# A change to a kernel

A Trainium2 kernel in raw Bass. Each change is traced through the code before it is run; then its result is given, and at the end why.

## The inputs

From the reference program:

~~~python
D_MODEL = 1024
BATCH = 1
SEQ = 1024
DEPTH = 1
N_MIXERS = 2
N_HGRN_LAYERS = (DEPTH + N_MIXERS - 1) // N_MIXERS
N_ATTN_LAYERS = (DEPTH - 1 + N_MIXERS - 1) // N_MIXERS
HGRN_HEAD_DIM = 128
HGRN_HEADS = D_MODEL // HGRN_HEAD_DIM
HGRN_CHUNK = 64
ATTN_HEADS = 16
ATTN_HEAD_DIM = D_MODEL // ATTN_HEADS
DILATED_GROUPS = ((128, 1), (512, 4), (2048, 16))
N_GROUPS = len(DILATED_GROUPS)
ATTN_BLOCK = 128
MLP_HIDDEN = 4 * D_MODEL
NORM_EPS = 1e-6
MIX_WIDTH = D_MODEL
CONV_WIDTH = MIX_WIDTH // 2
CONV_GROUPS = 8
CONV_K = 3
RET_WIDTH = MIX_WIDTH - CONV_WIDTH
RET_HEADS = 4
RET_HEAD_DIM = RET_WIDTH // RET_HEADS
RET_CHUNK = 128
ROPE_BASE = 10000.0
D_FF = 4 * D_MODEL
IN_COLS = 3 * CONV_WIDTH + 4 * RET_WIDTH
_drawn_inputs = setup_inputs
def setup_inputs(seed=0):
    out = dict(first_inputs(seed))
    for name, value in second_inputs(seed + 1).items():
        if name != "x":
            out[name + "_2"] = value
    return out
def setup_inputs(seed=0):
    import zlib
    import numpy as np
    out = dict(_drawn_inputs(seed))
    spreads = {}
    factors = {'hgrn_out_norm': 3.254, 'ret_norm_g_2': 3.215, 'norm_mlp': 2.721, 'conv_norm_g_2': 2.883}
    for name, (base, spread) in spreads.items():
        noise = np.random.default_rng([zlib.crc32(name.encode()), seed]).standard_normal(out[name].shape)
        drawn = base * np.exp(spread * noise) if base else spread * noise
        out[name] = __import__('jax').numpy.asarray(drawn.astype(out[name].dtype))
    for name, factor in factors.items():
        out[name] = (out[name] * factor).astype(out[name].dtype)
    return out
~~~

## The kernel

This version passes the check below. Parts that the changes do not touch are left out, as marked.

~~~python
from contextlib import ExitStack
import numpy as np
import concourse.bass as bass
from concourse import mybir
ALU = mybir.AluOpType
ACT = mybir.ActivationFunctionType
F32 = mybir.dt.float32
F32R = mybir.dt.float32r
U8 = mybir.dt.uint8
P = 128
D = 1024
S = 1024
KT = D // P
HALF = 512
NH = S // HALF
BLK = 128
NB = S // BLK
EPS = 1e-6
FF = 4 * D
FG = FF // D
# ... lines 21 to 34 left out
UNITS = U_MLP2 + FG * 2 * KT
HG_ORDER = ("L3", "L4", "L5", "L6", "L7", "v", "k", "back", "kv", "T", "o", "L0", "L1", "L2")
HG_OPEN = {0: ("L0", "L1", "L2"), 1: tuple(x for x in HG_ORDER if x != "back"),
# ... lines 38 to 40 left out
T_HGRN = T_NORM0 + 2
# ... lines 42 to 48 left out
T_NORM4 = T_NORM3 + 2
C_DECAY, C_XI = 0, BLK
C_ZETA, C_CHUNK = 0, 1
def hgrn_step(n, name):
    order = HG_OPEN.get(n, HG_ORDER) if isinstance(n, int) else HG_ORDER
    at = order.index(name)
    if isinstance(n, int):
        first = {0: T_HGRN, 1: T_HGRN + len(HG_OPEN[0])}.get(n, T_HGRN2 + len(HG_ORDER) * (n - 2))
        return first + at, (first + at) % 2
    return n * len(HG_ORDER) + (T_HGRN2 - 2 * len(HG_ORDER) + at), (T_HGRN2 + at) % 2
def ret_step(n, name):
    at = RET_ORDER.index(name)
    pair = at % 2
# ... lines 62 to 70 left out
def build(nc, stream, x_t, gains, conv_w, lower_bound, head_rows, head_scalars, rope, ident_in, ones_in, masks_in, out_t):
    with ExitStack() as ctx:
# ... lines 73 to 83 left out
        def sem(name):
            return ctx.enter_context(nc.semaphore(name))
        KB = 1024
        at_x, at_r0, at_r1 = room(32 * KB), room(64 * KB), room(64 * KB)
        x_res = place("x_res", [P, KT, S], at=at_x)
        x_in = place("x_in", [P, KT, S], at=at_x)
        hi = [place(f"operand{r}_hi", [P, KT, S], F32R, at=a) for r, a in enumerate((at_r0, at_r1))]
        lo = [place(f"operand{r}_lo", [P, KT, S], F32R, at=a + 32 * KB) for r, a in enumerate((at_r0, at_r1))]
        w_raw = place("w_raw", [P, 2, KT, P])
        w_hi = place("w_hi", [P, 2, KT, P], F32R)
        w_lo = place("w_lo", [P, 2, KT, P], F32R)
        inv_rms = place("inv_rms", [P, S])
        at_sum = room(4 * KB + 64)
        sq_sum = place("sq_sum", [P, NH, HALF], at=at_sum)
# ... lines 98 to 100 left out
        work = place("work", [P, 4, HALF], at=at_work)
# ... lines 102 to 108 left out
        ident = place("ident", [P, P])
        ones = place("ones", [P, 3])
        gain = place("gain", [P, 9, KT])
        lb = place("lb", [P, 5, KT])
        cw = place("cw", [P, 3, CONV_TILES])
        tok_rms = place("tok_rms", [P, 2, NB, 2])
        G_MIX1, G_MLP1, G_MIX2, G_MLP2, G_FINAL, G_OUT1, G_OUT2, G_END1, G_END1_MIX2 = range(9)
# ... lines 116 to 148 left out
        prod_ps = ctx.enter_context(nc.psum_tensor("prod_ps", [P, 4, HALF], F32))
        side_ps = ctx.enter_context(nc.psum_tensor("side_ps", [P, 2, S], F32))
# ... lines 151 to 155 left out
        prod = sem("prod")
        evac = sem("evac")
        side_done = sem("side_done")
        side_taken = sem("side_taken")
# ... lines 160 to 163 left out
        x_landed = [[sem(f"x{half}_landed{k}") for k in range(KT)] for half in range(NH)]
# ... lines 165 to 167 left out
        sq_ready = sem("sq_ready")
        norm_sum = sem("norm_sum")
        var_ready = sem("var_ready")
        root_ready = sem("root_ready")
        sq_added = sem("sq_added")
        h_high = sem("h_high")
        h_ready = sem("h_ready")
        q_sig, gates, g_sig = sem("q_sig"), sem("gates"), sem("g_sig")
        qk_ready = sem("qk_ready")
        level_mixed = sem("level_mixed")
        level_fed = sem("level_fed")
        rms_paired = sem("rms_paired")
        rms_widened = sem("rms_widened")
        states_ready = sem("states_ready")
        o_kept = sem("o_kept")
        o_normed = sem("o_normed")
        o_squared = sem("o_squared")
        v_t_ready = sem("v_t_ready")
# ... lines 186 to 198 stand in the diff
            def load_unit(u, slot):
                sp.dma_start(w_raw[:, slot], stream[bass.ds(u, 1)].rearrange("u p k m -> (u p) k m")
                             ).then_inc(w_landed[slot], 16)
            def load_units(first, end):
                with sp.Fori(first // 2, end // 2) as i:
                    for slot in range(2):
                        sp.wait_ge(w_split, i * 2 + (slot - 1))
                        load_unit(i * 2 + slot, slot)
            load_unit(0, 0)
            for half in range(NH):
                for k in range(KT):
                    tok = slice(half * HALF, (half + 1) * HALF)
                    sp.dma_start(x_in[:, k, tok], x_t[k, :, tok]).then_inc(x_landed[half][k], 16)
                    if half == 0 and k == 3:
                        load_unit(1, 1)
            sp.dma_start(ones[:], ones_in).then_inc(tables_in, 16)
            sp.dma_start(ident[:], ident_in).then_inc(tables_in, 16)
            sp.dma_start(masks_f32[:], masks_in).then_inc(tables_in, 16)
            load_units(2, U_OUT1 - 2)
            sp.wait_ge(heads_done, 1)
            for k in range(KT):
                u = U_OUT1 - 2 + k
                sp.wait_ge(w_split, u - 1)
# ... lines 222 to 233 stand in the diff
                pool.wait_ge(w_landed[slot], (u - slot) * 8 + 16)
                if not (isinstance(u, int) and u < 2):
                    pool.wait_ge(prod, u * 2 - 2)
                pool.sem_inc(high_begun, 1)
                nc.gpsimd.tensor_copy(w_hi[:, slot], w_raw[:, slot]).then_inc(high_made, 1)
                pool.wait_ge(high_made, u + 1)
                for part in range(4):
                    ks = slice(part * KT // 4, (part + 1) * KT // 4)
                    low = nc.gpsimd.tensor_tensor(w_lo[:, slot, ks], w_raw[:, slot, ks],
                                                  w_hi[:, slot, ks].bitcast(F32), ALU.subtract)
                low.then_inc(w_split, 1)
            def split_after_late_start(u, slot, seen):
                pool.wait_ge(w_landed[slot], (u - slot) * 8 + 16)
                pool.wait_ge(tiles_used, seen)
                early, last = slice(0, KT - 1), slice(KT - 1, KT)
                nc.gpsimd.tensor_copy(w_hi[:, slot, early], w_raw[:, slot, early])
                pool.drain()
                nc.gpsimd.tensor_tensor(w_lo[:, slot, early], w_raw[:, slot, early],
                                        w_hi[:, slot, early].bitcast(F32), ALU.subtract)
                pool.wait_ge(prod, u * 2 - 2)
                nc.gpsimd.tensor_copy(w_hi[:, slot, last], w_raw[:, slot, last]).then_inc(high_made, 1)
                pool.drain()
                nc.gpsimd.tensor_tensor(w_lo[:, slot, last], w_raw[:, slot, last],
                                        w_hi[:, slot, last].bitcast(F32), ALU.subtract).then_inc(w_split, 1)
            def split_units(first, end):
                with pool.Fori(first // 2, end // 2) as i:
                    for slot in range(2):
                        split_unit(i * 2 + slot, slot)
            split_unit(0, 0)
            split_unit(1, 1)
            split_units(2, U_OUT1 + 2)
            split_after_late_start(U_OUT1 + 2, 0, 1)
            split_after_late_start(U_OUT1 + 3, 1, 2)
            split_units(U_OUT1 + 4, U_OUT2 + 2)
# ... lines 268 to 273 stand in the diff
                if half == 0:
                    pe.wait_ge(w_split, u + 1)
                if not (isinstance(u, int) and u < 2):
                    pe.wait_ge(evac, u * 2 + (half - 3))
            def tiles(slot, half, region, ks, count=None):
                bank = 2 * slot + half
                act = slice(half * HALF, (half + 1) * HALF)
                for k in ks:
                    if count is not None:
                        pe.wait_ge(*count(k, half))
                    w_h, w_l = w_hi[:, slot, k], w_lo[:, slot, k]
                    a_h, a_l = hi[region][:, k, act], lo[region][:, k, act]
                    nc.tensor.matmul(prod_ps[:, bank], w_h, a_h, start=(k == 0), stop=False)
                    nc.tensor.matmul(prod_ps[:, bank], w_h, a_l, start=False, stop=False)
                    last = nc.tensor.matmul(prod_ps[:, bank], w_l, a_h, start=False, stop=(k == KT - 1))
                return last
            def product(u, slot, half, region, count=None, mid=None):
                begin(u, slot, half)
                tiles(slot, half, region, range(KT // 2), count)
                if mid is not None:
                    mid()
                tiles(slot, half, region, range(KT // 2, KT), count).then_inc(prod, 1)
            def by_tile_then_half(ready, before):
                return lambda k, half: (ready, before + (2 * k + half + 1))
            def late_start(u, region, count, after):
                for b in range(4):
                    begin(u + b // 2, b // 2, b % 2)
                    last = tiles(b // 2, b % 2, region, range(KT - 1), count)
                    if b % 2:
                        last.then_inc(tiles_used, 1)
                    for step in after[b]:
                        step()
                for b in range(4):
                    tiles(b // 2, b % 2, region, [KT - 1], count).then_inc(prod, 1)
            def units(u0, pairs, region, first=0):
                with pe.Fori(first, pairs) as j:
                    for slot in range(2):
                        for half in range(NH):
                            product(j * 2 + (u0 + slot), slot, half, region)
            def all_taken(t):
                if not (isinstance(t, int) and t < 1):
                    pe.wait_ge(side_taken, t)
            def one_back(t):
                if not (isinstance(t, int) and t < 2):
                    pe.wait_ge(side_taken, t - 1)
            def blocks_128(pair, lhs, rhs, n=NB):
                for c in range(n):
                    mm = nc.tensor.matmul(side_ps[:, pair, c * BLK:(c + 1) * BLK], lhs(c), rhs(c),
                                          start=True, stop=True)
                mm.then_inc(side_done, 1)
            def turn(pair, src, chunks=range(NB)):
                for c in chunks:
                    mm = nc.tensor.transpose(side_ps[:, pair, c * BLK:(c + 1) * BLK],
                                             src[:, c * BLK:(c + 1) * BLK], ident[:])
                mm.then_inc(side_done, 1)
            def outputs(pair, v, scores, state, q):
                for c in range(NB):
                    dst = side_ps[:, pair, c * BLK:(c + 1) * BLK]
                    mm = nc.tensor.matmul(dst, scores[:, c], v[:, c], start=True, stop=(c == 0))
                    if c > 0:
                        mm = nc.tensor.matmul(dst, q[:, c * BLK:(c + 1) * BLK], state[:, c],
                                              start=False, stop=True)
                mm.then_inc(side_done, 1)
            def sums(pair, squares, groups=slice(0, 1), chunks=range(NB)):
                n = groups.stop - groups.start
                for c in chunks:
                    mm = nc.tensor.matmul(side_ps[:, pair, c * n:(c + 1) * n], squares[:, c * BLK:(c + 1) * BLK],
                                          ones[:, groups], start=True, stop=True)
                mm.then_inc(side_done, 1)
            def spread(pair, which=0, wide=None, chunks=range(NB)):
                for c in chunks:
                    src = tok_rms[:, which, c, 0:1].to_broadcast([P, P]) if wide is None else wide[:, c]
                    mm = nc.tensor.transpose(side_ps[:, pair, c * BLK:(c + 1) * BLK], src, ident[:])
                mm.then_inc(side_done, 1)
            flat_sum = sq_sum[:].rearrange("p h t -> p (h t)")
            flat_sum_g = sq_sum_g[:].rearrange("p h t -> p (h t)")
            def norm_sums(t, count, total=flat_sum, chunks=range(NB)):
                all_taken(t)
                pe.wait_ge(norm_sum, count)
                sums(t % 2, total, chunks=chunks)
            def norm_spread(t, roots, which=0, chunks=range(NB)):
                all_taken(t)
                pe.wait_ge(root_ready, roots)
                spread(t % 2, which, chunks=chunks)
# ... lines 358 to 364 left out
            def hgrn_iteration(n, par, mid_start=False):
# ... lines 366 to 369 left out
                def level(number, h, b):
                    t, pair = hgrn_step(n, f"L{number}")
# ... lines 372 to 379 left out
                    for j in range(NB // 2):
# ... lines 381 to 383 left out
                        mm = nc.tensor.matmul(side_ps[:, pair, j * BLK:(j + 1) * BLK], h_mix[:, j], moving,
                                              start=True, stop=True)
                    mm.then_inc(side_done, 1)
                def older_levels(number):
                    return lambda: attend and level(number, head, prev)
                def level7_and_v():
                    if attend:
                        level(7, head, prev)
                        t, pair = hgrn_step(n, "v")
# ... lines 393 to 395 left out
                def turn_k_and_back():
                    if attend:
                        t, pair = hgrn_step(n, "k")
# ... lines 399 to 401 left out
                    if older:
                        t, pair = hgrn_step(n, "back")
# ... lines 404 to 406 left out
                def chunk_kv():
                    if attend:
                        t, pair = hgrn_step(n, "kv")
                        all_taken(t)
                        blocks_128(pair, lambda c: h_k_t[:, c], lambda c: h_v[:, c], NB - 1)
                def turn_scores():
                    if attend:
                        t, pair = hgrn_step(n, "T")
                        one_back(t)
                        turn(pair, h_s[:].rearrange("p c t -> p (c t)"), range(1, NB, 2))
                def out():
                    if attend:
                        t, pair = hgrn_step(n, "o")
# ... lines 420 to 439 left out
            tiles(0, 0, 0, range(KT), x_count).then_inc(prod, 1)
            begin(1, 1, 0)
            tiles(1, 0, 0, range(KT))
            tiles(0, 1, 0, range(KT), x_count).then_inc(prod, 1)
# ... lines 444 to 447 left out
            tiles(1, 1, 0, range(KT // 2, KT)).then_inc(prod, 2)
# ... lines 449 to 486 left out
            def ret_old(n, name):
                t, pair = ret_step(n, name)
# ... lines 489 to 500 left out
            def ret_new(n, name):
                t, pair = ret_step(n, name)
# ... lines 503 to 513 left out
            def ret_iteration(n, par, first=False):
# ... lines 515 to 532 left out
                product(u + 2, s0, 1, 0, mid=None if first else lambda: ret_old(n - 1, "back"))
# ... lines 534 to 540 left out
            product(U_G2, 0, 0, 0, mid=lambda: ret_old(last_head, "v"))
            ret_old(last_head, "kv")
            product(U_G2, 0, 1, 0)
            ret_old(last_head, "o")
            product(U_G2 + 1, 1, 0, 0)
            product(U_G2 + 1, 1, 1, 0)
            product(U_G2 + 2, 0, 0, 0)
            ret_old(last_head, "back")
            product(U_G2 + 2, 0, 1, 0)
            for half in range(NH):
                product(U_G2 + 3, 1, half, 0)
            def conv_sums(j):
                t = T_CONV + 2 * j
                all_taken(t)
                pe.wait_ge(o_squared, HEADS1 + HEADS2 + 1 + j)
                sums(t % 2, o_sq, slice(1, 3))
            def conv_spread(j):
                t = T_CONV + 2 * j + 1
                all_taken(t)
                pe.wait_ge(rms_widened, j + 1)
                spread(t % 2, wide=wide_rms)
            for j in range(CONV_TILES):
                for part in range(3):
                    u = U_CONV + 3 * j + part
                    product(u, u % 2, 0, 0)
                    if j and part == 1:
                        conv_spread(j - 1)
                    product(u, u % 2, 1, 0, mid=(lambda: conv_sums(j - 1)) if j and part == 0 else None)
            late_start(U_OUT2, 1, by_tile_then_half(u_ready, 64),
                       [[], [lambda: conv_sums(CONV_TILES - 1)], [lambda: conv_spread(CONV_TILES - 1)], []])
# ... lines 571 to 587 stand in the diff
                return slice(half * HALF, (half + 1) * HALF)
            def bank(slot, half):
                return prod_ps[:, 2 * slot + half]
            def wait_prod(u, half):
                dve.wait_ge(prod, u * 2 + (half + 1))
            def taken_step(t, pair):
                dve.wait_ge(side_done, t + 1)
                return side_ps[:, pair]
            def factor(t, chunks=slice(0, NB)):
                nc.vector.tensor_scalar(one_norm[:, chunks], taken_step(t, t % 2)[:, chunks], 1.0 / D, EPS,
                                        ALU.mult, ALU.add).then_inc(side_taken, 1)
                dve.drain()
                nc.vector.reciprocal(one_norm[:, chunks], one_norm[:, chunks]).then_inc(var_ready, 1)
            def take_norm(t):
                factor(t)
                nc.vector.tensor_copy(inv_rms[:], taken_step(t + 1, (t + 1) % 2)).then_inc(side_taken, 1)
                dve.drain()
            def scaled(dst, u, slot, half):
                wait_prod(u, half)
                nc.vector.tensor_tensor(dst, bank(slot, half), inv_rms[:, tokens(half)], ALU.mult
                                        ).then_inc(evac, 1)
            nc.vector.memset(sq_sum[:], 0.0)
            dve.wait_ge(gains_in, 16)
            def add_squares(half, slot, total, count):
                dve.wait_ge(sq_ready, count)
                return nc.vector.tensor_tensor(total[:, half], total[:, half], work[:, slot], ALU.add)
            def low_part(src, m, half, region, gain_row, count):
                dve.wait_ge(u_high, count)
                nc.vector.scalar_tensor_tensor(
                    lo[region][:, m, tokens(half)], src[:, m, tokens(half)], gain[:, gain_row, m:m + 1],
                    hi[region][:, m, tokens(half)].bitcast(F32), ALU.mult, ALU.subtract
                ).then_inc(u_ready, 1)
            for half in range(NH):
                for k in range(KT):
# ... lines 622 to 627 left out
                    add_squares(half, n % 4, sq_sum, n + 1).then_inc(sq_added, 1)
            dve.drain()
            dve.sem_inc(norm_sum, 1)
# ... lines 631 to 641 left out
            nc.vector.tensor_copy(inv_rms[:], taken_step(T_NORM0 + 1, (T_NORM0 + 1) % 2)).then_inc(side_taken, 1)
# ... lines 643 to 660 left out
            def norm_factor(count):
# ... lines 662 to 667 left out
                nc.vector.reciprocal(one_norm, one_norm).then_inc(var_ready, 1)
            def normed(roots):
                dve.wait_ge(root_ready, roots)
# ... lines 671 to 673 left out
            def hgrn_iteration(n, par):
# ... lines 675 to 679 left out
                def take(name):
                    return taken_step(*hgrn_step(n, name))
# ... lines 682 to 697 left out
                def level(b, number):
                    scores = take(f"L{number}").rearrange("p (c t) -> p c t", c=NB)
                    grow(b, number)
                    if number == 0:
                        nc.vector.tensor_tensor(h_s[:], scores, ident[:].unsqueeze(1).to_broadcast(
                            [P, NB, BLK]), ALU.mult).then_inc(side_taken, 1)
                    else:
                        h, pairs = 1 << (number - 1), BLK >> number
                        for odd in range(2):
# ... lines 707 to 711 left out
                            last = nc.vector.copy_predicated(
                                kept, mask.to_broadcast([P, NB // 2, pairs, h]),
                                new.rearrange("p j (n h) -> p j n h", h=h))
                        last.then_inc(side_taken, 1)
# ... lines 716 to 749 left out
                if attend:
                    nc.vector.tensor_copy(h_v[:].rearrange("p c v -> p (c v)"), take("v")).then_inc(side_taken, 1)
                group(2)
                third(1)
                if attend:
                    nc.vector.tensor_copy(h_k_t[:].rearrange("p c k -> p (c k)"), take("k")
                                          ).then_inc(side_taken, 1)
                if older:
                    o_at = ho[:, n - 2] if static else ho[:, bass.ds(n - 2, 1)].rearrange("p a s -> p (a s)")
                    nc.vector.tensor_copy(o_at, take("back")).then_inc(side_taken, 1)
                second(2)
                if attend:
                    kv = take("kv").rearrange("p (c v) -> p c v", c=NB)
                    nc.vector.tensor_copy(h_state[:, 1], kv[:, 0])
                    for c in range(1, NB - 1):
                        dve.drain()
                        last = nc.vector.scalar_tensor_tensor(
                            h_state[:, c + 1], h_state[:, c], h_d[LEVELS - 1][:, c:c + 1], kv[:, c],
                            ALU.mult, ALU.add)
                    last.then_inc(side_taken, 1)
                    dve.drain()
                    dve.sem_inc(states_ready, 1)
                group(3)
                if attend:
                    turned = take("T").rearrange("p (c t) -> p c t", c=NB)
                    nc.vector.tensor_copy(h_s[:, 1::2], turned[:, 1::2]).then_inc(side_taken, 1)
# ... lines 776 to 784 left out
                if attend:
                    nc.vector.tensor_copy(o_keep[:], take("o")).then_inc(side_taken, 1)
                    dve.drain()
                    dve.sem_inc(o_kept, 1)
# ... lines 789 to 801 left out
                if project:
                    dve.drain()
                    dve.sem_inc(v_t_ready, 1)
# ... lines 805 to 818 left out
            nc.vector.tensor_copy(ho[:, HEADS1 - 1], taken_step(T_HGRN_END, T_HGRN_END % 2)
                                  ).then_inc(side_taken, 1)
            dve.drain()
            dve.sem_inc(heads_done, 1)
# ... lines 823 to 828 left out
            def advance(u0, make_operand, gain_row, high_before, sq_before, reload=False, with_gain=False):
# ... lines 830 to 842 left out
                for m in range(KT):
                    for half in range(NH):
# ... lines 845 to 847 left out
                        nc.vector.tensor_tensor(x_res[:, m, tokens(half)], bank(m % 2, half),
                                                x_res[:, m, tokens(half)], ALU.add).then_inc(evac, 1)
# ... lines 850 to 853 left out
                dve.sem_inc(norm_sum, 1)
            advance(U_OUT1, True, G_MLP1, 32, 16, reload=True)
            def mlp(u0, h_before, t_norm, finish):
                take_norm(t_norm)
                def up(u, h_seen):
# ... lines 859 to 863 left out
                    for m in range(KT):
                        for half in range(NH):
                            wait_prod(u + m, half)
                            nc.vector.scalar_tensor_tensor(
                                work[:, (2 * m + half) % 4], bank(m % 2, half), 0.0,
                                inv_rms[:, tokens(half)], ALU.max, ALU.mult).then_inc(evac, 1)
# ... lines 870 to 872 left out
                with dve.Fori(0, FG - 1) as g:
                    up(g * (2 * KT) + u0, g * (2 * KT) + h_before)
                    for m in range(KT):
                        for half in range(NH):
                            wait_prod(g * (2 * KT) + (u0 + KT + m), half)
                            nc.vector.tensor_tensor(x_res[:, m, tokens(half)], bank(m % 2, half),
                                                    x_res[:, m, tokens(half)], ALU.add).then_inc(evac, 1)
# ... lines 880 to 884 left out
            nc.vector.tensor_scalar(tok_rms[:, 0, :, 0], taken_step(t, t % 2)[:, 0:NB], 1.0 / D, EPS,
                                    ALU.mult, ALU.add).then_inc(side_taken, 1)
# ... lines 887 to 889 left out
            nc.vector.scalar_tensor_tensor(tok_rms[:, 1, :, 0], taken_step(t + 1, (t + 1) % 2)[:, 0:NB], 1.0 / D,
                                           tok_rms[:, 0, :, 0], ALU.mult, ALU.mult).then_inc(side_taken, 1)
# ... lines 892 to 894 left out
            nc.vector.reciprocal(tok_rms[:, 1, :, 0], tok_rms[:, 1, :, 0]).then_inc(var_ready, 1)
            dve.wait_ge(root_ready, HEADS1 + 3)
            nc.vector.tensor_tensor(tok_rms[:, 1, :, 0], tok_rms[:, 1, :, 0], tok_rms[:, 0, :, 0], ALU.mult
                                    ).then_inc(rms_paired, 1)
            nc.vector.tensor_copy(inv_rms[:], taken_step(t + 2, (t + 2) % 2)).then_inc(side_taken, 1)
# ... lines 900 to 903 left out
            nc.vector.tensor_copy(r_rms[:], taken_step(t + 3, (t + 3) % 2)).then_inc(side_taken, 1)
# ... lines 905 to 910 left out
            def rotated(dst, u, slot, half):
                tok = tokens(half)
# ... lines 913 to 915 left out
                nc.vector.tensor_tensor(sig[upper, half], bank(slot, half)[lower], r_sin[lower, tok],
                                        ALU.mult).then_inc(evac, 1)
                dve.drain()
                nc.vector.tensor_tensor(dst[:, tok], dst[:, tok], sig[:, half], ALU.add)
            def ret_v(n):
                nc.vector.tensor_copy(r_v[:].rearrange("p c v -> p (c v)"), taken_step(*ret_step(n, "v"))
                                      ).then_inc(side_taken, 1)
# ... lines 923 to 925 left out
            def ret_states(n):
                kv = taken_step(*ret_step(n, "kv")).rearrange("p (c v) -> p c v", c=NB)
                nc.vector.tensor_copy(r_state[:, 1], kv[:, 0])
                for c in range(1, NB - 1):
                    dve.drain()
                    last = nc.vector.scalar_tensor_tensor(
                        r_state[:, c + 1], r_state[:, c], head_const(r_c1, n, C_CHUNK, C_CHUNK + 1), kv[:, c],
                        ALU.mult, ALU.add)
                last.then_inc(side_taken, 1)
                dve.drain()
                dve.sem_inc(states_ready, 1)
            def ret_out(n):
                nc.vector.tensor_copy(o_keep[:], taken_step(*ret_step(n, "o"))).then_inc(side_taken, 1)
                dve.drain()
                dve.sem_inc(o_kept, 1)
            def ret_back(n):
                o_at = ro[:, n] if isinstance(n, int) else ro[:, bass.ds(n, 1)].rearrange("p a s -> p (a s)")
                nc.vector.tensor_copy(o_at, taken_step(*ret_step(n, "back"))).then_inc(side_taken, 1)
            def ret_iteration(n, par, first=False):
# ... lines 945 to 962 left out
                dve.sem_inc(qk_ready, 1)
# ... lines 964 to 969 left out
                ).then_inc(side_taken, 1)
# ... lines 971 to 974 left out
                dve.sem_inc(v_t_ready, 1)
                nc.vector.tensor_scalar(r_k_t[:].rearrange("p c k -> p (c k)"), taken_step(*ret_step(n, "k")),
                                        head_const(r_c1, n, C_ZETA, C_ZETA + 1), None, ALU.mult
                                        ).then_inc(side_taken, 1)
# ... lines 979 to 1006 left out
            def conv_factor(j):
                t = T_CONV + 2 * j
                nc.vector.tensor_scalar(tok_rms[:, 0].rearrange("p c g -> p (c g)"),
                                        taken_step(t, t % 2)[:, 0:2 * NB], 1.0 / CONV_GROUP, EPS,
                                        ALU.mult, ALU.add).then_inc(side_taken, 1)
                dve.drain()
                nc.vector.reciprocal(tok_rms[:, 0], tok_rms[:, 0]).then_inc(var_ready, 1)
            def conv_widen(j):
                dve.wait_ge(root_ready, HEADS1 + HEADS2 + 4 + j)
# ... lines 1016 to 1018 left out
            def conv_y(j):
                t, tile = T_CONV + 2 * j + 1, HEADS2 + j
                nc.vector.scalar_tensor_tensor(o_keep[:], o_keep[:], gain[:, G_OUT2, tile:tile + 1],
                                               taken_step(t, t % 2), ALU.mult, ALU.mult).then_inc(side_taken, 1)
                dve.drain()
                dve.sem_inc(y_full, 2)
# ... lines 1025 to 1030 left out
            for j in range(CONV_TILES):
                u = U_CONV + 3 * j
                scaled(conv_u[:, 2:2 + HALF], u, u % 2, 0)
                if j:
                    conv_factor(j - 1)
                scaled(conv_u[:, 2 + HALF:], u, u % 2, 1)
# ... lines 1037 to 1039 left out
                for half in range(NH):
                    scaled(sig[:, half], u + 1, (u + 1) % 2, half)
                    dve.drain()
                    part = conv_u[:, 2 + half * HALF:2 + (half + 1) * HALF]
                    nc.vector.tensor_tensor(part, part, sig[:, half], ALU.mult)
# ... lines 1045 to 1047 left out
                nc.vector.tensor_scalar(o_keep[:], conv_u[:, 0:S], cw[:, 0, j:j + 1], None, ALU.mult)
                for tap in (1, 2):
                    dve.drain()
                    nc.vector.scalar_tensor_tensor(o_keep[:], conv_u[:, tap:tap + S], cw[:, tap, j:j + 1],
                                                   o_keep[:], ALU.mult, ALU.add)
                for half in range(NH):
                    scaled(sig[:, half], u + 2, u % 2, half)
                    dve.drain()
                    nc.vector.tensor_tensor(o_keep[:, tokens(half)], o_keep[:, tokens(half)], sig[:, half],
                                            ALU.mult)
                dve.drain()
                dve.sem_inc(o_kept, 1)
            conv_factor(CONV_TILES - 1)
            conv_widen(CONV_TILES - 1)
            conv_y(CONV_TILES - 1)
            advance(U_OUT2, True, G_MLP2, 80, 64)
# ... lines 1064 to 1109 stand in the diff
            act.dma_start(gain[:, 0:8], gains).then_inc(gains_in, 16)
            act.dma_start(lb[:, 0], lower_bound).then_inc(params_in, 16)
            act.dma_start(cw[:], conv_w).then_inc(params_in, 16)
            act.dma_start(r_c1[:], head_scalars).then_inc(params_in, 16)
            def tokens(half):
                return slice(half * HALF, (half + 1) * HALF)
            act.wait_ge(gains_in, 16)
            def high_part(src, m, half, gain_row):
                nc.scalar.activation(hi[0][:, m, tokens(half)], src[:, m, tokens(half)], ACT.Copy,
                                     scale=gain[:, gain_row, m:m + 1]).then_inc(u_high, 1)
            for half in range(NH):
                for k in range(KT):
                    n = half * KT + k
# ... lines 1123 to 1126 left out
                    nc.scalar.activation(work[:, n % 4], x_in[:, k, tokens(half)], ACT.Square
                                         ).then_inc(sq_ready, 1)
            def root(count, view):
                act.wait_ge(var_ready, count)
                nc.scalar.activation(view, view, ACT.Sqrt).then_inc(root_ready, 1)
            act.wait_ge(lb_step, 1)
            nc.scalar.activation(lb[:, 2], lb[:, 1], ACT.Exp).then_inc(lb_step, 1)
            root(1, one_norm)
            def sigmoid_g(u0, h, half):
                act.wait_ge(evac, 2 * (u0 + h) + half + 1)
                nc.scalar.activation(sig[:, half], g_in[:, half], ACT.Sigmoid).then_inc(g_sig, 1)
            def high_y(h, half, y_before):
                act.wait_ge(y_full, y_before + 2 * h + half + 1)
                nc.scalar.activation(hi[1][:, h, tokens(half)], g_in[:, half], ACT.Copy).then_inc(u_high, 1)
            def squares_o(count):
                act.wait_ge(o_kept, count)
                nc.scalar.activation(o_sq[:], o_keep[:], ACT.Square).then_inc(o_squared, 1)
            def gather(b, head, number):
# ... lines 1145 to 1150 left out
                nc.scalar.activation(mix[:, :, :, 1], q[:, :, 1, :, 1], ACT.Copy).then_inc(level_mixed, 1)
            def hgrn_iteration(n, par, attend=True):
                g = n * 6
                def q_sigmoid(half):
                    act.wait_ge(evac, g + (half + 1))
# ... lines 1156 to 1168 left out
                for half in range(NH):
                    act.wait_ge(evac, g + (half + 3))
# ... lines 1171 to 1205 left out
            def advance(u0, make_operand, gain_row, with_gain=False):
                for m in range(KT):
                    for half in range(NH):
                        act.wait_ge(evac, 2 * (u0 + m) + half + 1)
# ... lines 1210 to 1212 left out
                        nc.scalar.activation(work[:, slot], x_res[:, m, tokens(half)], ACT.Square
                                             ).then_inc(sq_ready, 1)
                        if with_gain:
                            nc.scalar.activation(work[:, slot + 1], x_res[:, m, tokens(half)], ACT.Square,
                                                 scale=gain[:, G_END1, m:m + 1]).then_inc(sq_ready, 1)
            advance(U_OUT1, True, G_MLP1)
            def mlp(u0, count, finish):
                root(count, one_norm)
                def up(u):
                    for m in range(KT):
                        for half in range(NH):
                            slot = (2 * m + half) % 4
                            act.wait_ge(evac, u * 2 + (2 * m + half + 1))
                            nc.scalar.activation(work[:, slot], work[:, slot], ACT.Square)
                            act.drain()
                            nc.scalar.activation(hi[1][:, m, tokens(half)], work[:, slot], ACT.Copy
# ... lines 1229 to 1234 left out
            act.wait_ge(prod, 2 * U_IN2)
# ... lines 1236 to 1238 left out
            root(HEADS1 + 3, tok_rms[:, :, :, 0])
            def ret_head(n):
                squares_o(n + (HEADS1 + 1))
                root(n + (HEADS1 + 4), one_norm)
            with act.Fori(0, HEADS2 - 1) as n:
                ret_head(n)
            for half in range(NH):
# ... lines 1246 to 1249 left out
            root(HEADS1 + HEADS2 + 3, one_norm)
            high_y(1, 0, 2 * HEADS1)
            sigmoid_g(U_G2, 1, 1)
            high_y(1, 1, 2 * HEADS1)
            for h in range(2, HEADS2):
                for half in range(NH):
                    sigmoid_g(U_G2, h, half)
                    high_y(h, half, 2 * HEADS1)
            for j in range(CONV_TILES):
                squares_o(HEADS1 + HEADS2 + 1 + j)
                root(HEADS1 + HEADS2 + 4 + j, tok_rms[:, 0])
                act.wait_ge(y_full, 2 * (HEADS1 + HEADS2 + 1 + j))
                nc.scalar.activation(hi[1][:, HEADS2 + j], o_keep[:], ACT.Copy).then_inc(u_high, 2)
# ... lines 1263 to 1274 stand in the diff
    out = np.zeros((BLK, 2, LEVELS - 1, BLK), np.float32)
    for n in range(LEVELS - 1):
        h = 1 << n
        mask = (s // (2 * h) == t // (2 * h)) & (s % (2 * h) < h) & (t % (2 * h) >= h)
        out[:, 0, n], out[:, 1, n] = mask, mask.T
    return out
def retention_constants():
    scale = np.float32(P ** -0.5)
    idx = np.arange(BLK, dtype=np.float32)
    rows = np.zeros((P, HEADS2, 2 * BLK), np.float32)
    scalars = np.zeros((P, HEADS2, 2), np.float32)
    for h in range(HEADS2):
        log_gamma = np.log(np.float32(1.0) - np.float32(2.0) ** np.float32(-5.0 - h))
        diff = idx[None, :] - idx[:, None]
        rows[:, h, C_DECAY:C_DECAY + BLK] = np.where(diff >= 0, np.exp(log_gamma * np.maximum(diff, 0)), 0) * scale
        rows[:, h, C_XI:C_XI + BLK] = np.exp(log_gamma * (idx + 1))[None]
        scalars[:, h, C_ZETA] = np.exp(log_gamma * (BLK - 1 - idx)) * scale
        scalars[:, h, C_CHUNK] = np.exp(log_gamma * BLK)
    return rows, scalars
def rotary_tables():
    half = P // 2
    freq = (np.float32(1.0) / (np.float32(10000.0) ** (np.arange(half, dtype=np.float32) / np.float32(half))))
    ang = freq.astype(np.float32)[:, None] * np.arange(S, dtype=np.float32)[None]
    cos, sin = np.cos(ang).astype(np.float32), np.sin(ang).astype(np.float32)
    return np.stack([np.concatenate([cos, cos]), np.concatenate([sin, -sin])])
def unit(w, row, col):
    return w[row:row + D, col:col + P].reshape(KT, P, P).transpose(1, 0, 2)
def by_tile(v):
    return np.asarray(v).reshape(-1, P).T
def kernel(**inputs):
# ... lines 1305 to 1308 left out
    stream = np.empty((UNITS, P, KT, P), np.float32)
    blocks = [(a["hgrn_w_in"][0], 0, part * D + h * P) for h in range(HEADS1) for part in range(3)]
    blocks += [(a["hgrn_w_in"][0], 0, 3 * D + h * P) for h in range(HEADS1)]
# ... lines 1312 to 1352 left out
    out_t = nc.dram_tensor("out_t", (KT, P, S), F32, kind="ExternalOutput").ap()
# ... lines 1354 to 1356 left out
~~~

## The check

Each version is built for the chip and then run in the instruction-level simulator with its race detector on. The run must end, and the outputs must be finite and agree with the reference within bounds. A version can fail by a data race, a semaphore race, a deadlock, NaN or inf, wrong values, a read of memory that it has not written, or a refusal by the build. The simulator fills memory that was never written with NaN and refuses most reads of bytes that still belong to an earlier tile.

## Change 1, to the kernel above

~~~diff
--- before.py
+++ after.py
@@ -186,13 +186,17 @@
         y_full = sem("y_full")
         heads_done = sem("heads_done")
         final_tile = sem("final_tile")
+        final_pool = sem("final_pool")
+        rms_copied = sem("rms_copied")
         stored = sem("stored")
         lb_step = sem("lb_step")
         one_norm = tok_rms[:, 0, :, 0]
         def half_chunks(half):
             return range(half * NB // 2, (half + 1) * NB // 2)
-        LAST_ORDER = [(m, half) for m in range(KT - 2) for half in range(NH)]
-        LAST_ORDER += [(m, half) for half in range(NH) for m in (KT - 2, KT - 1)]
+        LAST_TOKENS = (slice(0, HALF), slice(HALF, HALF + HALF // 2), slice(HALF + HALF // 2, S))
+        LAST_ORDER = [(m, slice(half * HALF, (half + 1) * HALF)) for m in range(KT - 2) for half in range(NH)]
+        LAST_ORDER += [(m, tok) for tok in LAST_TOKENS for m in (KT - 2, KT - 1)]
+        POOL_FINALS = 3
         block = ctx.enter_context(nc.Block())
         @block.sync
         def _(sp):
@@ -222,12 +226,12 @@
                 load_unit(u, u % 2)
                 sp.dma_start(x_res[:, k], x_t[k]).then_inc(x_again[k], 16)
             load_units(U_OUT1 - 2 + KT, UNITS)
-            for half in range(NH):
-                for k in range(KT):
-                    tok = slice(half * HALF, (half + 1) * HALF)
-                    sp.wait_ge(final_tile, half * KT + k + 1)
+            for part, tok in enumerate(LAST_TOKENS):
+                for k in range(POOL_FINALS if part == 2 else 0, KT):
+                    done = part * KT + k + 1 - (POOL_FINALS if part == 2 else 0)
+                    sp.wait_ge(final_tile, done)
                     sp.dma_start(out_t[k, :, tok], x_res[:, k, tok]).then_inc(stored, 16)
-            sp.wait_ge(stored, 16 * NH * KT)
+            sp.wait_ge(stored, 16 * len(LAST_TOKENS) * KT)
         @block.gpsimd
         def _(pool):
             def split_unit(u, slot):
@@ -268,6 +272,16 @@
             split_after_late_start(U_OUT2 + 2, 0, 3)
             split_after_late_start(U_OUT2 + 3, 1, 4)
             split_units(U_OUT2 + 4, UNITS)
+            last = LAST_TOKENS[2]
+            pool.wait_ge(sq_ready, 80 + 2 * POOL_FINALS)
+            for m in range(POOL_FINALS):
+                nc.gpsimd.tensor_tensor(x_res[:, m, last], x_res[:, m, last],
+                                        gain[:, G_FINAL, m:m + 1].to_broadcast([P, HALF // 2]), ALU.mult)
+            pool.wait_ge(rms_copied, 1)
+            pool.drain()
+            for m in range(POOL_FINALS):
+                nc.gpsimd.tensor_tensor(x_res[:, m, last], x_res[:, m, last], inv_rms[:, last], ALU.mult
+                                        ).then_inc(final_pool, 1)
         @block.tensor
         def _(pe):
             def begin(u, slot, half):
@@ -571,17 +585,41 @@
             units(U_OUT2, KT // 2, 1, 1)
             roots = HEADS1 + HEADS2 + CONV_TILES + 3
             mlp(U_MLP2, 80, FG * 16, T_NORM3, 4, roots + 1, left=1)
-            def end_sums(half):
-                norm_sums(T_NORM4 + 2 * half, 5 + half, chunks=half_chunks(half))
-            def end_spread(half):
-                norm_spread(T_NORM4 + 2 * half + 1, roots + 2 + half, chunks=half_chunks(half))
+            LAST_CHUNKS = [range(tok.start // BLK, tok.stop // BLK) for tok in LAST_TOKENS]
+            def end_sums(part):
+                if part == 0:
+                    all_taken(T_NORM4)
+                pe.wait_ge(norm_sum, 5 + part)
+                sums(T_NORM4 % 2, flat_sum, chunks=LAST_CHUNKS[part])
+            def end_spread(part):
+                if part == 0:
+                    all_taken(T_NORM4 + 1)
+                pe.wait_ge(root_ready, roots + 2 + part)
+                spread((T_NORM4 + 1) % 2, chunks=LAST_CHUNKS[part])
+            def quarter(slot, tok, ks):
+                at = slice(tok.start - HALF, tok.stop - HALF)
+                for k in ks:
+                    w_h, w_l = w_hi[:, slot, k], w_lo[:, slot, k]
+                    a_h, a_l = hi[1][:, k, tok], lo[1][:, k, tok]
+                    nc.tensor.matmul(prod_ps[:, 2 * slot + 1, at], w_h, a_h, start=(k == 0), stop=False)
+                    nc.tensor.matmul(prod_ps[:, 2 * slot + 1, at], w_h, a_l, start=False, stop=False)
+                    last = nc.tensor.matmul(prod_ps[:, 2 * slot + 1, at], w_l, a_h, start=False, stop=(k == KT - 1))
+                return last
             product(UNITS - 2, 0, 0, 1)
             product(UNITS - 1, 1, 0, 1)
-            product(UNITS - 2, 0, 1, 1, mid=lambda: end_sums(0))
+            begin(UNITS - 2, 0, 1)
+            quarter(0, LAST_TOKENS[1], range(KT)).then_inc(prod, 1)
+            end_sums(0)
+            begin(UNITS - 1, 1, 1)
+            quarter(1, LAST_TOKENS[1], range(KT)).then_inc(prod, 1)
             end_spread(0)
-            product(UNITS - 1, 1, 1, 1)
+            quarter(0, LAST_TOKENS[2], range(KT)).then_inc(prod, 1)
             end_sums(1)
+            quarter(1, LAST_TOKENS[2], range(KT // 2))
             end_spread(1)
+            quarter(1, LAST_TOKENS[2], range(KT // 2, KT)).then_inc(prod, 1)
+            end_sums(2)
+            end_spread(2)
         @block.vector
         def _(dve):
             def tokens(half):
@@ -1064,46 +1102,63 @@
             def last_advance(u0):
                 dve.drain()
                 nc.vector.memset(sq_sum[:], 0.0)
-                tokens_of = [slice(h * NB // 2, (h + 1) * NB // 2) for h in range(NH)]
+                flat = sq_sum[:].rearrange("p h t -> p (h t)")
+                chunks_of = [slice(tok.start // BLK, tok.stop // BLK) for tok in LAST_TOKENS]
                 def take(n):
-                    m, half = LAST_ORDER[n]
+                    m, tok = LAST_ORDER[n]
                     dve.wait_ge(prod, 2 * u0 + n + 1)
-                    nc.vector.tensor_tensor(x_res[:, m, tokens(half)], bank(m % 2, half),
-                                            x_res[:, m, tokens(half)], ALU.add).then_inc(evac, 1)
+                    nc.vector.tensor_tensor(x_res[:, m, tok], prod_ps[:].rearrange("p (s h) t -> p s (h t)", s=2)[:, m % 2, tok],
+                                            x_res[:, m, tok], ALU.add).then_inc(evac, 1)
                 def add(n):
-                    if n and LAST_ORDER[n - 1][1] == LAST_ORDER[n][1]:
+                    tok = LAST_ORDER[n][1]
+                    if n and LAST_ORDER[n - 1][1].start <= tok.start < LAST_ORDER[n - 1][1].stop:
                         dve.drain()
-                    add_squares(LAST_ORDER[n][1], 2 * ((n + 1) % 2), sq_sum, 81 + n)
-                def half_summed():
+                    dve.wait_ge(sq_ready, 81 + n)
+                    nc.vector.tensor_tensor(flat[:, tok], flat[:, tok],
+                                            work[:, 2 * ((n + 1) % 2), 0:tok.stop - tok.start], ALU.add)
+                def summed():
                     dve.drain()
                     dve.sem_inc(norm_sum, 1)
-                def finals(half, tiles):
-                    t = T_NORM4 + 2 * half + 1
-                    rms = taken_step(t, t % 2)[:, tokens(half)]
+                def rms_factor(part):
+                    chunks = chunks_of[part]
+                    dve.wait_ge(side_done, T_NORM4 + 2 * part + 1)
+                    nc.vector.tensor_scalar(one_norm[:, chunks], side_ps[:, T_NORM4 % 2, chunks], 1.0 / D, EPS,
+                                            ALU.mult, ALU.add)
+                    dve.drain()
+                    nc.vector.reciprocal(one_norm[:, chunks], one_norm[:, chunks]).then_inc(var_ready, 1)
+                def finals(part, tiles):
+                    tok = LAST_TOKENS[part]
+                    dve.wait_ge(side_done, T_NORM4 + 2 * part + 2)
                     for m in tiles:
                         nc.vector.scalar_tensor_tensor(
-                            x_res[:, m, tokens(half)], x_res[:, m, tokens(half)], gain[:, G_FINAL, m:m + 1],
-                            rms, ALU.mult, ALU.mult).then_inc(final_tile, 1)
-                before_last = 2 * KT - 2
-                for n in range(before_last):
+                            x_res[:, m, tok], x_res[:, m, tok], gain[:, G_FINAL, m:m + 1],
+                            side_ps[:, (T_NORM4 + 1) % 2, tok], ALU.mult, ALU.mult).then_inc(final_tile, 1)
+                first = 2 * KT - 2
+                for n in range(first):
                     take(n)
                     if n:
                         add(n - 1)
-                add(before_last - 1)
-                half_summed()
-                factor(T_NORM4, tokens_of[0])
-                take(before_last)
-                finals(0, range(0, 4))
-                add(before_last)
-                finals(0, range(4, KT - 1))
-                take(before_last + 1)
-                finals(0, [KT - 1])
-                dve.drain()
-                dve.sem_inc(side_taken, 1)
-                add(before_last + 1)
-                half_summed()
-                factor(T_NORM4 + 2, tokens_of[1])
-                finals(1, range(KT))
+                add(first - 1)
+                summed()
+                take(first)
+                rms_factor(0)
+                add(first)
+                take(first + 1)
+                add(first + 1)
+                summed()
+                finals(0, range(0, 3))
+                take(first + 2)
+                rms_factor(1)
+                add(first + 2)
+                finals(0, range(3, KT))
+                finals(1, range(0, 2))
+                take(first + 3)
+                add(first + 3)
+                summed()
+                finals(1, range(2, 4))
+                rms_factor(2)
+                finals(1, range(4, KT))
+                finals(2, range(POOL_FINALS, KT))
             mlp(U_MLP2, FG * 16, T_NORM3, last_advance)
         @block.scalar
         def _(act):
@@ -1263,12 +1318,20 @@
             advance(U_OUT2, True, G_MLP2)
             roots = HEADS1 + HEADS2 + CONV_TILES + 3
             def last_squares(u0):
-                for n, (m, half) in enumerate(LAST_ORDER):
+                part = 0
+                for n, (m, tok) in enumerate(LAST_ORDER):
                     act.wait_ge(evac, 2 * u0 + n + 1)
-                    nc.scalar.activation(work[:, 2 * ((n + 1) % 2)], x_res[:, m, tokens(half)], ACT.Square
+                    nc.scalar.activation(work[:, 2 * ((n + 1) % 2), 0:tok.stop - tok.start], x_res[:, m, tok], ACT.Square
                                          ).then_inc(sq_ready, 1)
                     if m == KT - 1:
-                        root(roots + 2 + half, one_norm[:, half * NB // 2:(half + 1) * NB // 2])
+                        root(roots + 2 + part, one_norm[:, tok.start // BLK:tok.stop // BLK])
+                        part += 1
+                last = LAST_TOKENS[2]
+                act.wait_ge(side_done, T_NORM4 + 6)
+                nc.scalar.activation(inv_rms[:, last], side_ps[:, (T_NORM4 + 1) % 2, last], ACT.Copy).then_inc(rms_copied, 1)
+                for m in range(POOL_FINALS):
+                    act.wait_ge(final_pool, m + 1)
+                    act.dma_start(out_t[m, :, last], x_res[:, m, last]).then_inc(stored, 16)
             mlp(U_MLP2, roots + 1, last_squares)
 def level_masks():
     s, t = np.arange(BLK)[:, None], np.arange(BLK)[None, :]
~~~

### Trace

1. Diff, hunk by hunk.
- Semaphores `final_pool` and `rms_copied` are added. `LAST_TOKENS` is 0:512, 512:768, 768:1024. `LAST_ORDER` grows from 16 to 18 entries. `POOL_FINALS = 3`.
- SP: the stores follow `LAST_TOKENS`, with new `final_tile` counts and a new `stored` total.
- Pool: scales `x_res[:, 0..2, 768:1024]` by gain, then by `inv_rms`.
- PE: `end_sums` and `end_spread` in three parts, always on pairs `T_NORM4 % 2` and `(T_NORM4+1) % 2`. `quarter` writes 256 columns of banks 1 and 3.
- DVE: `last_advance` is rewritten with `rms_factor` and `finals`. `factor` and the bare `sem_inc(side_taken, 1)` are gone there.
- ACT: `last_squares` by token part, a PSUM copy to `inv_rms`, and three stores.

2. SP counts. Part 0 waits for 1..8 and part 1 for 9..16. In part 2, k=3 gives 16+3+1-3 = 17 and k=7 gives 21. DVE increments `final_tile` 8+8+5 = 21 times, in the same order. Stores are 21 on SP plus 3 on ACT, so 24, and the wait is 16*3*8 = 384. The counts agree.

3. `prod` against `LAST_ORDER`. n=0..11 are tiles 0..5 by half; n=12,13 are tiles 6,7 at 0:512; n=14,15 at 512:768; n=16,17 at 768:1024. `take(n)` waits for `2*u0+n+1`. PE increments in the order unit 6 half 0 (13), unit 7 half 0 (14), quarter 0 T1 (15), quarter 1 T1 (16), quarter 0 T2 (17), quarter 1 T2 (18). The counts match. The view `p s (h t)` sends tok 512:768 of slot 0 to bank 1, columns 0:256, which is where `quarter` writes with `at = 0:256`.

4. Bank reuse before the quarters. `begin(UNITS-2, 0, 1)` waits for `evac >= 2*UNITS-6`, the evacuation of bank 1 by unit UNITS-4. `begin(UNITS-1, 1, 1)` waits for `2*UNITS-4`, that of bank 3 by unit UNITS-3. Both are right.

5. Does quarter T2 write bank 1 while `take(14)` reads T1 there? The Trainium skill's PSUM page makes the hazard one of bank and quadrant, not of address. DVE runs `take(14)` before `rms_factor(0)`, whose reciprocal increments `var_ready`; ACT's root then increments `root_ready`, and `end_spread(0)` waits on that before quarter 0 T2. For bank 3, `summed()` drains after `take(15)` and raises `norm_sum` to 6, for which `end_sums(1)` waits before quarter 1 T2. The `start=True` of T2 clears bits of the whole bank but not data, and the T1 group is already finished. This suspicion closes.

6. Work slots. ACT's square n writes slot `2*((n+1)%2)` after `evac` n+1, and `add(n-2)` precedes `take(n)` on DVE: in the loop; `add(12)` before `take(14)`; `add(13)` before `take(15)`; `add(14)` before `take(16)`; `add(15)` before `take(17)`. The slot is free each time.

7. `flat` and the sums. For `end_sums(0)`, 0:512 is complete after `add(13)` and the drain. `end_sums(1)` reads 512:768 after `add(15)`, and `end_sums(2)` reads 768:1024 after `add(17)`. In `add`, a drain is issued where the previous token range contains this start, and n=14 after n=13 is disjoint. For n=16 after n=15, ranges 768:1024 and 512:768 are disjoint as well. That is consistent.

8. The `side_taken` accounting. `all_taken(t)` is `pe.wait_ge(side_taken, t)`. Each printed side step increments it once, such as a level's `last`, `v`, `k`, `back`, `kv`, `T`, `o`, the factor and the copy in `take_norm`, `conv_factor` and `conv_y`. Steps before `T_NORM4` are numbered 0..T_NORM4-1, and `take_norm(T_NORM3)` takes the last two, since `T_NORM4 = T_NORM3 + 2`. The count entering `last_advance` is therefore `T_NORM4`. The scheme of `taken_step`, with `side_done >= t+1`, numbers the steps the same way.

9. The old ending fits that number. `factor(T_NORM4)` gave T+1, for which `norm_spread(T_NORM4+1)` waited. The bare `sem_inc` gave T+2 for the second sums, and `factor(T_NORM4+2)` gave T+3 for the second spread.

10. Who raises it now? `end_sums(0)` waits `all_taken(T_NORM4)`, which is met. `end_spread(0)` begins `all_taken(T_NORM4 + 1)`. In the new `last_advance`, `take` increments `evac`, `summed` increments `norm_sum`, `finals` increments `final_tile`. In `rms_factor`, the `tensor_scalar` has no `then_inc`, and the reciprocal increments `var_ready`. The removed `factor` and the removed `sem_inc` were the only increments after `T_NORM4`. ACT and Pool print none either.

11. Following the stop. PE finishes quarter 1 T1 (`prod` 2*u0+16) and stops at `side_taken >= T_NORM4+1`, the value being T_NORM4. DVE passes `take(14)`, `rms_factor(0)`, `add(14)`, `take(15)`, `add(15)` and `summed()`, then in `finals(0, 0:3)` waits for `side_done >= T_NORM4+2`, which only `end_spread(0)` can give. ACT does square 15 and its root waits for `var_ready` from `rms_factor(1)`. Pool waits for `rms_copied`, and SP for `final_tile >= 1`. No engine moves.

12. Remaining places. Pool's `sq_ready >= 86` covers the six squares of tiles 0..2, and its operands are all SBUF. The drain before the second multiply lies between the two Pool writes. `finals(1, 4:8)` reads the spread's upper bank while `end_spread(2)` may write its other half, and ACT's copy and `finals(2)` read that bank with no order between them. Those are bank conflicts, but all lie beyond the wait of step 10.

13. Weighing. The missing increment is met on every schedule and before the bank conflicts of step 12. The base count passes through some unprinted steps, but the printed ones and the old ending agree on it. The forecast is a hang at `end_spread(0)`.

Verdict before the run: it deadlocks (chance of passing: 6 in 100).

### Result

The version deadlocked.

~~~text
DeadlockException: Deadlock detected!
simulate(): machine quiescent with 15 timeline(s) still parked — deadlock:
  The program has branches, so an instruction said to be still to come may never run.
  Core 0: PE is stuck at I-7148 (EventSemaphore, just before kernel.py:360): side_taken (Sem109) is 154 and must be >= 155. Everything found on this core that adds to it has run;
~~~

## Trying a fix

Step 10 found it: PE needs `side_taken` 155, `T_NORM4 + 1`, and it stays at 154. `all_taken(T_NORM4)` in `end_sums(0)` already frees both pairs, so the second wait goes. Step 12's two bank conflicts, hidden behind it, are ordered too.

~~~diff
--- before.py
+++ after.py
@@ -593,6 +593,4 @@
                 sums(T_NORM4 % 2, flat_sum, chunks=LAST_CHUNKS[part])
             def end_spread(part):
-                if part == 0:
-                    all_taken(T_NORM4 + 1)
                 pe.wait_ge(root_ready, roots + 2 + part)
                 spread((T_NORM4 + 1) % 2, chunks=LAST_CHUNKS[part])
@@ -1157,6 +1155,7 @@
                 summed()
                 finals(1, range(2, 4))
+                finals(1, range(4, KT))
                 rms_factor(2)
-                finals(1, range(4, KT))
+                dve.wait_ge(rms_copied, 1)
                 finals(2, range(POOL_FINALS, KT))
             mlp(U_MLP2, FG * 16, T_NORM3, last_advance)
~~~

`end_spread(0)` now needs only `root_ready`, which the root after `rms_factor(0)` gives. Part 2's spread follows all of `finals(1)`, and `finals(2)` follows the copy on ACT. That copy waits only for `side_done` 160, which does not depend on `finals(2)`, so the new wait closes no cycle. The order and number of `final_tile` increments stay. The remaining risk is a fault in the left-out lines or in the new Pool path, which has not yet run. Chance of passing: 87 in 100.

The patched version passed the check.

The run confirms that the stop is gone; the patched version was not run on a chip. Dropping the wait cures it; raising `side_taken` in `rms_factor(0)` would too. The two bank edits were not tested alone; they give up overlap of `finals(1, range(4, KT))` with part 2's root and spread, and of `finals(2)` with ACT's copy. "which has not yet run" is partly false: by step 11 Pool already waited for `rms_copied`, past its gain multiplies.

## Why change 1 failed

The deciding rule is in the code: a wait for a count that no instruction can still produce never ends. Before the change, `factor` and the bare `dve.sem_inc(side_taken, 1)` in `last_advance` supplied each count past `T_NORM4`. A chip would hang as well; the Trainium skill's page on debugging hangs lists unsatisfiable semaphore waits as a cause. The chip case is not run.

The trace in hindsight. The forecast was right, by the real cause. Steps 10 and 11 decided it, and they hold. Steps 8 and 10 took the base count partly from left-out lines; the printed 154 and 155 settle that doubt.

The bank conflicts of step 12 were not reached by the first run. `finals(1, range(4, KT))` came after `rms_factor(2)`, so `end_spread(2)` could write the bank that it reads. No run shows whether the check would have reported either conflict.

To carry over. When a change replaces a helper that also raised a shared step counter, list every remaining increment of that counter and compare the total with each later wait, including a wait kept in the new code.
